# A change to a kernel

A Trainium2 kernel in Tile. Each change is traced through the code before it is run; then its result is given, and at the end why.

## The inputs

From the reference program:

~~~python
D_MODEL = 2048
BATCH = 1
SEQ = 1024
DEPTH = 1
DEC_BATCH = 8
DEC_SEQ = 16
PAST_LEN = 1024
CHUNK = 64
Q_BLOCK = 128
D_MIX = D_MODEL
D_POOL = D_MIX // 2
POOL_WINDOWS = (2, 4, 8, 16)
N_POOL_GROUPS = len(POOL_WINDOWS)
POOL_GROUP = D_POOL // N_POOL_GROUPS
POOL_HIST = max(POOL_WINDOWS) - 1
N_HEADS = 8
D_NOPE = 128
D_ROPE = 64
D_V = 128
D_MLA = N_HEADS * D_V
Q_RANK = D_MODEL // 4
KV_RANK = D_MODEL // 8
D_PLE = 256
ROPE_THETA = 10000.0
EPS = 1e-6
ATTN_SCALE = (D_NOPE + D_ROPE) ** -0.5
NEG_INF = -1e30
D_IN = 2 * D_POOL + Q_RANK + KV_RANK + D_ROPE + D_MLA
SPLIT_IDX = (D_POOL, 2 * D_POOL, 2 * D_POOL + Q_RANK, 2 * D_POOL + Q_RANK + KV_RANK,
             2 * D_POOL + Q_RANK + KV_RANK + D_ROPE)
kernel_name = 'hymba_pool_mla_streaming_step'
_drawn_inputs = setup_inputs
def setup_inputs(seed: int = 0) -> dict:
    key = jax.random.key(seed)
    ks = jax.random.split(key, 32)
    f32 = jnp.float32
    def nrm(k, shape, scale=1.0):
        return jax.random.normal(k, shape, f32) * scale
    def gain(k, n):
        return 1.0 + 0.1 * jax.random.normal(k, (DEPTH, n), f32)
    return {
        'x_prompt': nrm(ks[0], (BATCH, SEQ, D_MODEL)),
        'x_sample': nrm(ks[1], (DEC_BATCH, DEC_SEQ, D_MODEL)),
        'cache_ckv': nrm(ks[2], (DEPTH, DEC_BATCH, PAST_LEN, KV_RANK)),
        'cache_krope': nrm(ks[3], (DEPTH, DEC_BATCH, PAST_LEN, D_ROPE)),
        'state_pool': nrm(ks[4], (DEPTH, DEC_BATCH, POOL_HIST, D_POOL)),
        'p_prompt': nrm(ks[5], (DEPTH, BATCH, SEQ, D_PLE)),
        'p_sample': nrm(ks[6], (DEPTH, DEC_BATCH, DEC_SEQ, D_PLE)),
        'norm_g': gain(ks[7], D_MODEL),
        'w_in': nrm(ks[8], (DEPTH, D_MODEL, D_IN), D_MODEL ** -0.5),
        'q_norm_g': gain(ks[9], Q_RANK),
        'w_uq': nrm(ks[10], (DEPTH, Q_RANK, N_HEADS * (D_NOPE + D_ROPE)), Q_RANK ** -0.5),
        'kv_norm_g': gain(ks[11], KV_RANK),
        'w_ukv': nrm(ks[12], (DEPTH, KV_RANK, N_HEADS * (D_NOPE + D_V)), KV_RANK ** -0.5),
        'q_nope_g': gain(ks[13], D_NOPE),
        'q_rope_g': gain(ks[14], D_ROPE),
        'k_nope_g': gain(ks[15], D_NOPE),
        'k_rope_g': gain(ks[16], D_ROPE),
        'w_pool': nrm(ks[17], (DEPTH, N_POOL_GROUPS, POOL_GROUP, POOL_GROUP), POOL_GROUP ** -0.5),
        'pool_scale': gain(ks[18], D_POOL),
        'w_out': nrm(ks[19], (DEPTH, D_MIX, D_MODEL), D_MIX ** -0.5),
        'ple_norm_g': gain(ks[20], D_MODEL),
        'w_ple_gate': nrm(ks[21], (DEPTH, D_MODEL, D_MODEL), D_MODEL ** -0.5),
        'b_ple_gate': nrm(ks[22], (DEPTH, D_MODEL), 0.01),
        'w_ple': nrm(ks[23], (DEPTH, D_PLE, D_MODEL), D_PLE ** -0.5),
    }
def setup_inputs(seed=0):
    import zlib
    import numpy as np
    out = dict(_drawn_inputs(seed))
    spreads = {}
    factors = {'cache_ckv': 3.057,
     'cache_krope': 5.722,
     'q_norm_g': 8.0,
     'q_nope_g': 8.0,
     'q_rope_g': 8.0,
     'k_nope_g': 8.0,
     'ple_norm_g': 3.262,
     'b_ple_gate': 53.412}
    for name, (base, spread) in spreads.items():
        noise = np.random.default_rng([zlib.crc32(name.encode()), seed]).standard_normal(out[name].shape)
        drawn = base * np.exp(spread * noise) if base else spread * noise
        out[name] = __import__('jax').numpy.asarray(drawn.astype(out[name].dtype))
    for name, factor in factors.items():
        out[name] = (out[name] * factor).astype(out[name].dtype)
    return out
~~~

## The kernel

This version passes the check below. Parts that the changes do not touch are left out, as marked.

~~~python
from contextlib import ExitStack
import concourse.bass as bass
from concourse import mybir
F32 = mybir.dt.float32
F32R = mybir.dt.float32r
I32 = mybir.dt.int32
AF = mybir.ActivationFunctionType
ALU = mybir.AluOpType
AX = mybir.AxisListType
PSUM = bass.MemoryType.PSUM
DRAM = bass.MemoryType.DRAM
D = 2048
# ... lines 13 to 15 left out
NTOK = SEQ + NB * NS
P = 128
KT = D // P
TB = 384
NT = NTOK // TB
HIST = 15
H = 8
DN = 128
DR = 64
QR = 512
KVR = 256
# ... lines 27 to 31 left out
GAINS = (("norm_g", KT), ("ple_norm_g", KT), ("q_norm_g", 4), ("kv_norm_g", 2), ("b_ple_gate", KT), ("pool_scale", 8),
         ("q_nope_g", 1), ("k_nope_g", 1))
class K:
    def __init__(self, tc, io):
        self.tc, self.nc, self.io = tc, tc.nc, io
        self.n = 0
        self.queue = []
    def later(self, gen):
        if next(gen, self) is not self:
            self.queue.append(gen)
    def tick(self):
        self.queue = [g for g in self.queue if next(g, self) is not self]
    def name(self, s):
        self.n += 1
        return f"{s}_{self.n}"
    def t(self, pool, shape, tag, dt=F32, **kw):
        return pool.tile(shape, dt, tag=tag, name=self.name(tag), **kw)
    def split(self, hi, lo, src, scale=None, eng=None):
        nc = self.nc
        eng = eng or nc.vector
        if scale is None:
            nc.scalar.activation(hi, src, AF.Copy)
            eng.tensor_tensor(lo, src, hi, ALU.subtract)
        else:
            nc.scalar.activation(hi, src, AF.Copy, scale=scale)
            eng.scalar_tensor_tensor(lo, src, scale, hi, ALU.mult, ALU.subtract)
    def mm3(self, out, sh, sl, mh, ml, start, stop):
# ... lines 59 to 61 left out
        self.last = mm(out, sh, ml, start=False, stop=stop)
    def rsqrt(self, pool, y, v, tag):
# ... lines 64 to 66 left out
        ve.tensor_scalar(y.bitcast(I32), v.bitcast(I32), -0.5, RSQRT_SEED, ALU.mult, ALU.add)
        for _ in range(3):
            ve.tensor_tensor(a[:], y, y, ALU.mult)
            ve.scalar_tensor_tensor(a[:], a[:], -0.5, v, ALU.mult, ALU.mult)
            ve.scalar_tensor_tensor(y, a[:], 1.5, y, ALU.add, ALU.mult)
    def spread(self, pool, ps, out, r):
        nc = self.nc
        n = r.shape[1]
        rb = self.t(pool, [P, n, P], "sq")
# ... lines 76 to 78 left out
        nc.scalar.activation(out[:], ps[:, :n * P], AF.Copy)
def load_w(k, wp, src, chunks=range(KT // WKC), scales=None, bufs=5):
    nc = k.nc
    out = {}
    for c in chunks:
        raw = k.t(wp, [P, WKC, P], "wraw", bufs=3)
        nc.sync.dma_start(raw[:], src[:, c * WKC:(c + 1) * WKC, :])
        hi = k.t(wp, [P, WKC, P], "wh", F32R, bufs=bufs)
        lo = k.t(wp, [P, WKC, P], "wl", F32R, bufs=bufs)
        if scales is None:
            k.split(hi[:], lo[:], raw[:])
        else:
            for j in range(WKC):
                kt = c * WKC + j
                k.split(hi[:, j, :], lo[:, j, :], raw[:, j, :], scales[:, kt:kt + 1])
        out[c] = (hi, lo)
    return out
def project(k, ps, w, xh, xl, kts=range(KT)):
# ... lines 97 to 100 left out
class Quick:
    def __init__(self, k, wp, tp, ep, bank):
        self.k, self.wp, self.tp, self.ep, self.bank = k, wp, tp, ep, bank
        self.tail = lambda: None
    def raw(self, src, c):
        raw = self.k.t(self.wp, [P, 8, P], "wraw", bufs=3)
        self.k.nc.sync.dma_start(raw[:], src[:, 8 * c:8 * c + 8, :])
        return raw
    def hl(self, src, a=0, b=8):
        out = [self.k.t(self.wp, [P, 8, P], f"w{x}", F32R, bufs=5) for x in "hl"]
        self.k.split(out[0][:, a:b], out[1][:, a:b], src[:, a:b])
        return out
    def sums(self, src, c, rest):
        k, nc = self.k, self.k.nc
        sub = nc.vector.tensor_tensor
        r0, r1 = [self.raw(s, c) for s in src]
        w0 = self.hl(r0)
        a = k.t(self.tp, [P, 8, P], "wt", bufs=2)
        sub(a[:, :4], r1[:, :4], r0[:, :4], ALU.subtract)
        sub(a[:, 4:], r1[:, 4:], a[:, :4], ALU.subtract)
        w12 = self.hl(a)
        b = k.t(self.tp, [P, 8, P], "wt", bufs=2)
        sub(b[:, :4], r1[:, 4:], r1[:, :4], ALU.subtract)
        sub(b[:, 4:], r0[:, 4:], a[:, 4:], ALU.subtract)
        w34 = self.hl(b)
        w1 = self.hl(r1, 0 if rest else 4)
        return {1: (w0, 0), 2: (w0, 4), 5: (w12, 0), 6: (w12, 4), 7: (w34, 0), 4: (w34, 4), 3: (w1, 4),
                "rest": ((w0, 0), (w1, 0))}
    def product(self, ps, x, w, start, n=4):
        mm = self.k.nc.tensor.matmul
        (h, l), o = w
        for j in range(n):
            xh, xl = x[j]
            sh, sl = h[:, o + j, :], l[:, o + j, :]
            kw = dict(skip_group_check=not start)
            mm(ps, sh, xh[:], start=start and j == 0, stop=False, **kw)
            mm(ps, sl, xh[:], start=False, stop=False, **kw)
# ... lines 138 to 181 stand in the diff
    tc, nc, io = k.tc, k.nc, k.io
    es, left, xs, hs, ls = [ExitStack() for _ in range(5)]
    wp = es.enter_context(tc.tile_pool(name="p1w", bufs=1, side="right", reuse_waits="tile"))
    xp = es.enter_context(tc.tile_pool(name="p1x", bufs=1, side="right", reuse_waits="tile"))
    op = left.enter_context(tc.tile_pool(name="p1o", bufs=1, reuse_waits="tile"))
    hp = hs.enter_context(tc.tile_pool(name="p1h", bufs=1, reuse_waits="tile"))
    rp = xs.enter_context(tc.tile_pool(name="p1r", bufs=1, reuse_waits="tile"))
    pp = es.enter_context(tc.tile_pool(name="p1m", bufs=1, space=PSUM, reuse_waits="tile"))
    def bank():
        return k.t(pp, [P, 512], "mm", bufs=6)
    def aux_bank():
# ... lines 193 to 202 stand in the diff
    nc.scalar.activation(k.ones[:], k.ones[:], AF.Copy)
    R = k.t(hp, [P, 2 * TB], "R")
# ... lines 205 to 223 stand in the diff
    begun = set()
# ... lines 225 to 235 stand in the diff
        v = k.t(pool, [P, n], f"fv{n}")
# ... lines 237 to 243 stand in the diff
    def step(n=1):
# ... lines 245 to 262 stand in the diff
    def normalise():
        k.tick()
        for c in (0, 4, 1, 5, 2, 6, 3, 7):
            nc.vector.scalar_tensor_tensor(rows[c][:], rows[c][:], k.norm_g[:, c:c + 1], R[:], ALU.mult, ALU.mult)
    A = {}
    def put(n, j, src):
        hl = [k.t(op, [P, TB], f"{n}_{j}{x}", F32R) for x in "hl"]
        k.split(hl[0][:], hl[1][:], src)
        A[n, j] = hl
    def operands(j, a11, a12, a21, a22, s, put):
        sub = nc.vector.tensor_tensor
        put("11", j, a11)
        sub(s, a21, a22, ALU.add)
        put("S1", j, s)
        sub(s, s, a11, ALU.subtract)
        put("S2", j, s)
        put("12", j, a12)
        sub(a12, a12, s, ALU.subtract)
        put("S4", j, a12)
        sub(a21, a11, a21, ALU.subtract)
        put("S3", j, a21)
        put("22", j, a22)
    def first_operands(j):
        x, y = rows[j], rows[j + 4]
        operands(j, x[:, :TB], y[:, :TB], x[:, TB:], y[:, TB:], k.t(rp, [P, TB], "s")[:], put)
# ... lines 288 to 294 stand in the diff
    for i in range(EARLY):
        w, wn = wn, qk.hl(qk.raw(src[i + 1], 0)) if i + 1 < EARLY else None
        e = bank()[:, :TB]
        qk.product(e, X, (w, 0), True, 8)
        step(2)
        keep(i, 2, e, None)
    step(len(steps))
    xs.close()
    ap = hs.enter_context(tc.tile_pool(name="p1n", bufs=1, reuse_waits="tile"))
    qk.tp = es.enter_context(tc.tile_pool(name="p1t", bufs=1, side="right", reuse_waits="tile"))
    ep = qk.ep = es.enter_context(tc.tile_pool(name="p1e", bufs=1, side="right", reuse_waits="tile"))
    k.later(factors(ep, R2, 3, D))
    def key_weights(c):
        raw = k.t(wp, [P, 8, P], "wraw", bufs=3)
        nc.sync.dma_start(raw[:, :, :DR], io["w_kr"][:, 8 * c:8 * c + 8, :])
        hl = k.t(wp, [P, 8, P], "wh", F32R, bufs=5)
        k.split(hl[:, :, :DR], hl[:, :, DR:], raw[:, :, :DR])
        neg = k.t(wp, [P, 8, P], "wl", F32R, bufs=5)
        nc.vector.tensor_scalar_mul(neg[:, :4, :], hl[:, :4, :], -1.0)
# ... lines 314 to 319 stand in the diff
            for j in range(n):
                for y in range(2):
                    mm(ps, w[:, o + j, :], x[j][y][:], start=start and j + y == 0, stop=j + y == n,
                       skip_group_check=not start)
        def x(n):
            return [A[n, j] for j in range(4)]
        z, y, e = [bank()[:, :TB] for _ in range(3)]
        part(z, w, 0, x("11"), True)
# ... lines 328 to 344 stand in the diff
            c = 8 + 4 * h + j
            nc.sync.dma_start(a[i][:], io["xT"][t][:, c, :])
            nc.vector.scalar_tensor_tensor(a[i][:], a[i][:], k.norm_g[:, c:c + 1], R[:, t * TB:(t + 1) * TB],
                                           ALU.mult, ALU.mult)
        operands(j, *[x[:] for x in a], k.t(ap, [P, TB], "as")[:],
                 lambda n, j, s: nc.sync.dma_start(sc["sums"][:, 4 * OPS.index(n) + j, :], s))
    OPS = ("11", "S2", "12", "S1", "S3", "22", "S4")
    pairs = range(KR // 2)
    def chunk(c, prior, done, between, pairs=pairs):
        def weights(m):
# ... lines 355 to 372 stand in the diff
            raw = k.t(ap, [P, TB], f"a{j}")
            nc.sync.dma_start(raw[:], sc["sums"][:, 4 * OPS.index(n) + j, :])
            put(n, j, raw[:])
    hs.close()
    X = [last_block(1, j) for j in range(8)]
    def prior(i, t):
        q = k.t(ep, [P, TB], "q", bufs=3)
        nc.sync.dma_start(q[:], sc["part1"][t][:, i, :])
        return q
# ... lines 382 to 395 stand in the diff
        if kind in ("gp", "gm"):
            nc.scalar.activation(o[:], o[:], AF.Silu)
        nc.sync.dma_start(sc[kind][t][:, n, :], o[:])
        if kind not in ("ckv", "cq"):
            return
        if (kind, t) not in acc:
            acc[kind, t] = [k.t(lp, [P, TB], f"acc{t}"), 2 if kind == "ckv" else 4]
            nc.scalar.activation(acc[kind, t][0][:], o[:], AF.Square)
        else:
            sq = k.t(lp, [P, 3, P], "sq")
            nc.scalar.activation(sq[:].rearrange("p a b -> p (a b)"), o[:], AF.Square)
            nc.vector.tensor_tensor(acc[kind, t][0][:], acc[kind, t][0][:], sq[:].rearrange("p a b -> p (a b)"), ALU.add)
        acc[kind, t][1] -= 1
        if not acc[kind, t][1]:
            k.later(latent_factor(kind, t, acc[kind, t][0]))
    def ticks(m, i):
        k.tick()
    lp = ls.enter_context(tc.tile_pool(name="p1c", bufs=1, side="right", reuse_waits="tile"))
# ... lines 414 to 420 stand in the diff
    ls.close()
# ... lines 422 to 437 stand in the diff
    qk.pair(2 * last, 2 * last + 1, A, None, W, prior, finish, lambda i: mixer(last, i))
    qk.tail()
    left.close()
# ... lines 441 to 448 stand in the diff
def rope_tables(k, pool, tcos, tsin, gain2, scale):
    nc, io = k.nc, k.io
    g = k.t(pool, [P, 2, DR], "ropeg")
    nc.sync.dma_start(g[:], gain2.partition_broadcast(P))
    nc.sync.dma_start(tcos[:], io["rope_cos"])
    nc.sync.dma_start(tsin[:], io["rope_sin"])
    for tab, i in ((tcos, 0), (tsin, 1)):
        gb = g[:, i:i + 1, :].to_broadcast([P, 9, DR])
        nc.vector.scalar_tensor_tensor(tab[:], tab[:], float(scale), gb, ALU.mult, ALU.mult)
def rotate(k, out, xn, tmp, c, s, eng):
    h = DR // 2
    eng.tensor_tensor(tmp[..., :h], xn[..., h:], s[..., :h], ALU.mult)
    eng.tensor_tensor(tmp[..., h:], xn[..., :h], s[..., h:], ALU.mult)
    eng.tensor_tensor(xn, xn, c, ALU.mult)
    eng.tensor_tensor(out, xn, tmp, ALU.add)
def rope_key(k, lp, aux_bank, x, kc, ks, t, sc):
    nc = k.nc
    yield
    a = aux_bank()
# ... lines 468 to 470 left out
    hl = k.t(lp, [P, 3, P], "krhl")
    nc.scalar.activation(hl[:], av, AF.Copy)
    kr = k.t(lp, [P, 3, DR], "kr")
    nc.vector.tensor_tensor(kr[:], hl[:, :, :DR], hl[:, :, DR:], ALU.add)
    tmp = k.t(lp, [P, 3, DR], "krt")
    nc.vector.tensor_tensor(tmp[:], kr[:], kr[:], ALU.mult)
    v = k.t(lp, [P, 3], "krv")
    r = k.t(lp, [P, 3], "krr")
    nc.vector.tensor_reduce(v[:], tmp[:], AX.X, ALU.add)
    nc.vector.tensor_scalar(v[:], v[:], 1.0 / DR, EPS, ALU.mult, ALU.add)
    k.rsqrt(lp, r[:], v[:], "krs")
    nc.vector.tensor_tensor(kr[:], kr[:], r[:].unsqueeze(2).to_broadcast([P, 3, DR]), ALU.mult)
    o = k.t(lp, [P, 3, 2, DR], "kro")
# ... lines 484 to 487 left out
    yield
    yield
    b = aux_bank()
    for j in range(3):
        nc.tensor.transpose(b[:, j * P:(j + 1) * P], o[:, j, :, :].rearrange("p a c -> p (a c)"), k.ident[:])
    e = k.t(lp, [P, TB], "ev")
# ... lines 494 to 503 stand in the diff
        k.nc.sync.dma_start(raw, k.io["w_pool"][g])
        self.wh = k.t(pp, [P, 2, 256], "pwh", F32R)
        self.wl = k.t(pp, [P, 2, 256], "pwl", F32R)
        k.split(self.wh[:], self.wl[:], raw)
    def window(self, u, n, out, w, lead=()):
        k, pp, nc = self.k, self.pp, self.k.nc
        L = n + HIST
        shape = [P] + list(lead) + [L]
        cur = u
        step = 1
        i = 0
# ... lines 515 to 521 stand in the diff
        nc.vector.scalar_tensor_tensor(out, cur[..., HIST:], 1.0 / w, u[..., HIST:], ALU.mult, ALU.subtract)
        return cur
    def tile(self, ct, t):
        k, pp, nc, io = self.k, self.pp, self.k.nc, self.k.io
        src = self.sc["u"]
        g, c2 = divmod(ct, 2)
        w = 2 << g
        d = k.t(pp, [P, TB], "d")
        n = TB if t < NT - 1 else SEQ - TB * (NT - 1)
        u = k.t(pp, [P, HIST + TB], "u")
        if t == 0:
            nc.gpsimd.memset(u[:, :HIST], 0.0)
        else:
            nc.sync.dma_start(u[:, :HIST], src[t - 1][:, ct, TB - HIST:])
        nc.sync.dma_start(u[:, HIST:], src[t][:, ct, :])
        s = self.window(u[:, :HIST + n], n, d[:, :n], w)
        if t == 0:
            m = w - 1
            x = k.t(pp, [P, 16], "head")
            nc.vector.tensor_tensor(x[:, :m], s[:, HIST:HIST + m], self.inv[:, :m], ALU.mult)
            nc.vector.tensor_tensor(d[:, :m], x[:, :m], u[:, HIST:HIST + m], ALU.subtract)
        if t == NT - 1:
            nc.sync.dma_start(io["npool"][ct][:, 0, :], u[:, n:n + HIST])
            us = k.t(pp, [P, NB, HIST + NS], "us")
            nc.sync.dma_start(us[:, :, :HIST], io["state_pool"][ct])
# ... lines 547 to 560 stand in the diff
            for c in range(2):
                k.mm3(ps[:, :TB], self.wh[:, c, sl], self.wl[:, c, sl], hl[c][0][:], hl[c][1][:], c == 0, c == 1)
            nc.vector.scalar_tensor_tensor(gate[:], ps[:, :TB], k.pool_scale[:, n:n + 1], gate[:], ALU.mult, ALU.mult)
            nc.sync.dma_start(sc["mixp"][t][:, n, :], gate[:])
def consts(k):
    nc, io, cp = k.nc, k.io, k.cp
    n = io["gains"].shape[1]
    g = k.t(cp, [P, n], "gains")
    nc.sync.dma_start(g[:], io["gains"])
    o = 0
    for nm, w in GAINS:
        setattr(k, nm, g[:, o:o + w])
        o += w
    k.ident = k.t(cp, [P, P], "ident")
class Embed:
    def __init__(self, k, es, sc, banks, bufs=2):
        self.k, self.sc, self.banks, self.bufs = k, sc, banks, bufs
        self.at = None
        self.pl = es.enter_context(k.tc.tile_pool(name="p5a", bufs=1, side="right", reuse_waits="tile"))
        self.pp = es.enter_context(k.tc.tile_pool(name="p5p", bufs=1, space=PSUM, reuse_waits="tile"))
    def block(self, t, cts=range(KT), bank=None):
        k, nc, io, pl = self.k, self.k.nc, self.k.io, self.pl
        if t != self.at:
# ... lines 584 to 586 left out
            for c in range(2):
                raw = k.t(pl, [P, TB], "raw")
                nc.scalar.dma_start(raw[:], io["pT"][t][:, c, :])
                k.split(self.ph[:, c, :], self.pl_[:, c, :], raw[:])
        for ct in cts:
            raw = k.t(pl, [P, 2, P], "wraw", bufs=4)
            nc.scalar.dma_start(raw[:], io["w_ple"][ct])
            wh = k.t(pl, [P, 2, P], "wh", F32R, bufs=self.bufs)
            wl = k.t(pl, [P, 2, P], "wl", F32R, bufs=self.bufs)
            k.split(wh[:], wl[:], raw[:])
            ps = bank() if bank and ct % 3 else k.t(self.pp, [P, 512], "p", bufs=self.banks)
            for c in range(2):
                k.mm3(ps[:, :TB], wh[:, c, :], wl[:, c, :], self.ph[:, c, :], self.pl_[:, c, :], c == 0, c == 1)
            ev = k.t(pl, [P, TB], "ev", bufs=2)
            nc.vector.tensor_copy(ev[:], ps[:, :TB])
            nc.scalar.dma_start(self.sc["ple"][t][:, ct, :], ev[:])
class Shared:
    def __init__(self, k):
        self.left = ExitStack()
        pl = self.left.enter_context(k.tc.tile_pool(name="mid", bufs=1, reuse_waits="tile"))
        self.wkh = k.t(pl, [P, 2, H * DN], "wkh", F32R)
        self.wkl = k.t(pl, [P, 2, H * DN], "wkl", F32R)
    def late(self, k, es):
# ... lines 610 to 614 left out
        self.cnw = [k.t(pr, [P, KVR + 2], f"cnw{x}", F32R) for x in "hl"]
        for tl, v in zip(self.cnw, (1.0, 0.0)):
            k.nc.scalar.activation(tl[:, KVR:], k.ones[:, :2], AF.Copy, scale=v)
def phase2(k, sc, sh, fill):
    tc, nc, io = k.tc, k.nc, k.io
    NQ = H * NS
    es = ExitStack()
    pl = es.enter_context(tc.tile_pool(name="p2a", bufs=1, reuse_waits="tile"))
    def bank(tag):
        return k.t(pp, [P, 512], tag, bufs=5 if tag == "pb" else 2)
    def raw_w(shape, src):
        raw = k.t(pl, shape, "raw", bufs=2)
        nc.sync.dma_start(raw[:], src)
        return raw
    def latent(nm, j, n, g, sfx="", bufs=2):
        t, cols = blk(j)
        pool = pl if nm == "ckv" and not sfx else pq
        raw = k.t(pool, [P, n, P], "raw" + nm + sfx, bufs=bufs if nm == "ckv" else 1)
# ... lines 633 to 635 left out
        for i in range(n):
            nc.vector.scalar_tensor_tensor(raw[:, i, :], raw[:, i, :], g[:, i:i + 1], s[:], ALU.mult, ALU.mult)
        hi = k.t(pool, [P, n, P], nm + "h" + sfx, F32R, bufs=bufs)
        lo = k.t(pool, [P, n, P], nm + "l" + sfx, F32R, bufs=bufs)
        k.split(hi[:], lo[:], raw[:])
        if nm == "ckv":
# ... lines 642 to 645 left out
    def load_kv(c):
        sl = slice((c % 2) * 512, (c % 2 + 1) * 512)
        w = (wk, wv)[c // 2]
        k.split(w[0][:, :, sl], w[1][:, :, sl], raw_w([P, 2, 512], io["w_kv"][:, :, c * 512:(c + 1) * 512])[:])
    load_kv(0)
    ckv = {0: latent("ckv", 0, 2, k.kv_norm_g)}
    for c in range(1, 4):
        load_kv(c)
    ckv[1] = latent("ckv", 1, 2, k.kv_norm_g)
    gqk = k.t(pl, [P, 1], "gqk")
    nc.vector.scalar_tensor_tensor(gqk[:], k.q_nope_g, float(SCALE), k.k_nope_g, ALU.mult, ALU.mult)
    def inv_norms(*xs):
        v = k.t(pw, [P, len(xs), H], f"v{len(xs)}", bufs=2)
        r = k.t(pw, [P, len(xs), H], f"r{len(xs)}", bufs=2)
        for i, x in enumerate(xs):
            dim = x.shape[2]
            sq = k.t(pw, [P, H, dim], "sq")
            if dim == DN:
                for h in range(H):
                    nc.scalar.activation(sq[:, h, :], x[:, h, :], AF.Square, accum_out=v[:, i, h:h + 1])
            else:
                nc.scalar.activation(sq[:], x, AF.Square)
                nc.vector.tensor_reduce(v[:, i, :], sq[:], AX.X, ALU.add)
            nc.vector.tensor_scalar(v[:, i, :], v[:, i, :], 1.0 / dim, EPS, ALU.mult, ALU.add)
# ... lines 670 to 675 left out
    def keys(j):
        ch, cl, _ = ckv[j]
        kn = k.t(pw, [P, H, DN], "kn")
        vv = k.t(pw, [P, H, DN], "vv")
        for c in range(4):
# ... lines 681 to 686 left out
            src = ps[:].rearrange("p (h d) -> p h d", h=4)
# ... lines 688 to 703 left out
    def queries(j):
        ch, cl, _ = cq[j]
# ... lines 706 to 738 left out
    def hl(tag, shape, src):
        hi, lo = k.t(pw, shape, tag + "h", F32R), k.t(pw, shape, tag + "l", F32R)
        k.split(hi[:], lo[:], src)
        return hi, lo
# ... lines 743 to 752 left out
    def own_keys(c8):
# ... lines 754 to 766 left out
        for c in range(2):
# ... lines 768 to 771 left out
            sq = k.t(pw, [P, 4, DN], "sq")
# ... lines 773 to 794 left out
        raw = k.t(pl, [P, H, P], "raw", bufs=2)
# ... lines 796 to 800 left out
    pp = es.enter_context(tc.tile_pool(name="p2p", bufs=1, space=PSUM, reuse_waits="tile"))
    pq = es.enter_context(tc.tile_pool(name="p2c", bufs=1, reuse_waits="tile"))
    pw = es.enter_context(tc.tile_pool(name="p2b", bufs=1, reuse_waits="tile"))
# ... lines 804 to 809 left out
    ckv[8] = latent("ckv", 8, 2, k.kv_norm_g, "8", 1)
# ... lines 811 to 817 left out
    def query_steps(j):
        _, qn, qr = queries(j)
# ... lines 820 to 842 left out
        ckv[j], cq[j] = latent("ckv", j, 2, k.kv_norm_g), latent("cq", j, 4, k.q_norm_g)
# ... lines 844 to 854 left out
def out_units(k, pl, pp, wp, sc):
    nc, io = k.nc, k.io
    mix = [(k.t(pl, [P, 8, TB], f"M{t}h", F32R), k.t(pl, [P, 8, TB], f"M{t}l", F32R)) for t in range(NT)]
# ... lines 858 to 863 left out
    def units():
        w = load_w(k, wp, io["w_out"][0], range(2), bufs=4)
        for ct in range(KT):
            wn = load_w(k, wp, io["w_out"][ct + 1], range(2), bufs=4) if ct + 1 < KT else None
# ... lines 868 to 877 left out
def attend_prompt(k, sc):
    tc, nc, io = k.tc, k.nc, k.io
    es, left = ExitStack(), ExitStack()
    pl = left.enter_context(tc.tile_pool(name="p3a", bufs=1, reuse_waits="tile"))
# ... lines 882 to 903 left out
        raw = k.t(pl, [P, HW], "raw", bufs=4)
# ... lines 905 to 911 left out
    class Head:
        def __init__(self, h, first):
            self.h = h
            self.parts = [first]
            self.pts = {}
            self.gate = k.t(wl, [P, SEQ], "gate")
            self.out = k.t(wl, [P, SEQ], "out")
            for t in range(NT):
                n = min(TB, SEQ - t * TB)
                nc.sync.dma_start(self.gate[:, t * TB:t * TB + n], sc["gm"][t][:, h, :n])
# ... lines 922 to 954 left out
        def values(self, i):
            o = k.t(pp, [P, 256], "o", bufs=1)
            last = 2 * i + 1
# ... lines 958 to 972 left out
    wp = es.enter_context(tc.tile_pool(name="w", bufs=1, side="right", reuse_waits="tile"))
    fs = ExitStack()
    fp = fs.enter_context(tc.tile_pool(name="p3f", bufs=1, side="right", reuse_waits="tile"))
    pp = fs.enter_context(tc.tile_pool(name="p3p", bufs=1, space=PSUM, reuse_waits="tile"))
# ... lines 977 to 1001 left out
    for _ in units:
# ... lines 1003 to 1010 left out
def attend_samples(k, sc, sh, between, fill):
    tc, nc, io = k.tc, k.nc, k.io
    es = ExitStack()
    bp = es.enter_context(tc.tile_pool(name="p4w", bufs=1, side="right", reuse_waits="tile"))
    kp = tc.tile_pool(name="p4k", bufs=1, reuse_waits="tile")
    kb = kp.__enter__()
    pp = es.enter_context(tc.tile_pool(name="p4p", bufs=1, space=PSUM, reuse_waits="tile"))
# ... lines 1018 to 1032 left out
        raw = k.t(kb, [P, 2, HK * P], "raw", bufs=2)
# ... lines 1034 to 1044 left out
    def scores(b, f, l, q, ch, cl, ks):
# ... lines 1046 to 1048 left out
        for j in range(HK):
# ... lines 1050 to 1060 left out
            sq = k.t(kb, [P, H * DN], "sq", bufs=2)
# ... lines 1062 to 1137 left out
    with tc.issue_after(sh.last.ins):
        fill(lambda: k.t(pp, [P, 3, 512], "k", bufs=2)[:, 0, :])
    gate = k.t(bp, [P, H, P], "gate")
    nc.sync.dma_start(gate[:], sc["gm"][NT - 1][:, :, TB - P:])
    for g in range(4):
        raw = k.t(bp, [P, 2, 2 * DN], "raw", bufs=2)
# ... lines 1144 to 1146 left out
        k.split(wvh[:], wvl[:], raw[:])
        ps = k.t(pp, [P, 3, 512], "k", bufs=2)[:, 0, :2 * P].rearrange("p (a q) -> p a q", a=2)
        for i in range(2):
# ... lines 1150 to 1153 left out
            k.split(ph[:], pl_[:], pv[:, :, h, :, :].rearrange("p r b s -> p r (b s)"))
            for rt in range(2):
                k.mm3(ps[:, i, :], wvh[:, rt, hs], wvl[:, rt, hs], ph[:, rt, :], pl_[:, rt, :], rt == 0, rt == 1)
        gs = gate[:, 2 * g:2 * g + 2, :]
        nc.vector.tensor_tensor(gs, ps, gs, ALU.mult)
        nc.sync.dma_start(sc["mixm"][NT - 1][:, 2 * g:2 * g + 2, TB - P:], gs)
    es.close()
    yield
def phase5(k, sc, wp):
    tc, nc, io = k.tc, k.nc, k.io
    es = ExitStack()
    ep = es.enter_context(tc.tile_pool(name="p6e", bufs=1, reuse_waits="tile"))
    ms = ExitStack()
    mp = ms.enter_context(tc.tile_pool(name="p6m", bufs=1, reuse_waits="tile"))
    def bank():
        return k.t(pp, [P, 512], "mm", bufs=7)
    def ev():
        return k.t(ep, [P, TB], "ev", bufs=5)
    def block(pool, t, tag, n):
        return k.t(pool, [P, n, TB], f"{tag}{t}h", F32R), k.t(pool, [P, n, TB], f"{tag}{t}l", F32R)
    def fill(b, c, src):
        raw = ev()
        nc.sync.dma_start(raw[:], src)
        k.split(b[0][:, c, :], b[1][:, c, :], raw[:])
    mix = [block(mp, t, "M", KT // 2) for t in range(NT)]
    for t in range(NT):
        for c in range(KT // 2):
            fill(mix[t], c, sc["mixm"][t][:, c, :])
    yield
    pp = es.enter_context(tc.tile_pool(name="p6p", bufs=1, space=PSUM, reuse_waits="tile"))
    ap = es.enter_context(tc.tile_pool(name="p6a", bufs=1, side="right", reuse_waits="tile"))
    res = [block(ap, t, "A", KT) for t in range(NT - 1)]
    acc = [k.t(ep, [P, TB], f"R{t}") for t in range(NT)]
    half = range(KT // 2, KT)
    def w_out(ct):
        return load_w(k, wp, io["w_out"][ct], (2, 3), bufs=4)
    def w_gate(ct):
        return load_w(k, wp, io["w_ple_gate"][ct], scales=k.ple_norm_g, bufs=4)
    w = w_out(0)
    for ct in range(KT):
        wn = w_out(ct + 1) if ct + 1 < KT else None
        for t in range(NT):
            ps = bank()
            project(k, ps[:, :TB], w, *mix[t], half)
            h = ev()
            nc.sync.dma_start(h[:], sc["hp"][t][:, ct, :])
            nc.vector.tensor_tensor(h[:], ps[:, :TB], h[:], ALU.add)
            if t < NT - 1:
                k.split(res[t][0][:, ct, :], res[t][1][:, ct, :], h[:])
            else:
                nc.sync.dma_start(sc["h"][:, ct, :], h[:])
            if ct == 0:
                nc.scalar.activation(acc[t][:], h[:], AF.Square)
            else:
                sq = k.t(ep, [P, TB], "sq")
                nc.scalar.activation(sq[:], h[:], AF.Square)
                nc.gpsimd.tensor_tensor(acc[t][:], acc[t][:], sq[:], ALU.add)
        w = wn
    ms.close()
    w = w_gate(0)
    lp = es.enter_context(tc.tile_pool(name="p6l", bufs=1, reuse_waits="tile"))
    res.append(block(lp, NT - 1, "A", KT))
    for c in range(KT):
        fill(res[-1], c, sc["h"][:, c, :])
    R = acc
    for t in range(NT):
        a = k.t(pp, [P, 512], "aux")
        for j in range(3):
            nc.tensor.matmul(a[:, j:j + 1], acc[t][:, j * P:(j + 1) * P], k.ones[:, :1], start=True, stop=True)
        v = k.t(ep, [P, 3], "v", bufs=2)
        r = k.t(ep, [P, 3], "r", bufs=2)
        nc.vector.tensor_scalar(v[:], a[:, :3], 1.0 / D, EPS, ALU.mult, ALU.add)
        k.rsqrt(ep, r[:], v[:], "rs")
        k.spread(ep, k.t(pp, [P, 512], "aux"), R[t], r)
    for ct in range(KT):
        wn = w_gate(ct + 1) if ct + 1 < KT else None
        for t in range(NT):
            hi, lo = res[t]
            ps = bank()
            project(k, ps[:, :TB], w, hi, lo)
            e, g = ev(), ev()
            nc.sync.dma_start(e[:], sc["ple"][t][:, ct, :])
            h = ev()
            nc.gpsimd.tensor_tensor(h[:], hi[:, ct, :], lo[:, ct, :], ALU.add)
            nc.vector.tensor_tensor(g[:], ps[:, :TB], R[t][:], ALU.mult)
            nc.scalar.activation(g[:], g[:], AF.Sigmoid, bias=k.b_ple_gate[:, ct:ct + 1])
            nc.vector.tensor_tensor(g[:], g[:], e[:], ALU.mult)
            nc.vector.tensor_tensor(g[:], g[:], h[:], ALU.add)
            nc.sync.dma_start(io["yT"][ct][:, t, :], g[:])
        w = wn
    es.close()
    yield
# ... lines 1246 to 1252 stand in the diff
    sc["sums"] = k.t(dp, [P, 28, TB], "sums")
    sc["h"] = k.t(dp, [P, KT, TB], "h2")
    sc["kT"] = k.t(dp, [H, DN, SEQ], "kT")
    sc["v"] = k.t(dp, [H, P, 8, DN], "v")
    sc["qT"] = k.t(dp, [H, DN, SEQ], "qT")
    sc["qrT"] = k.t(dp, [H, DR, NTOK], "qrT")
    return sc
def layer(tc, io):
    k = K(tc, io)
    with tc.tile_pool(name="dram", bufs=1, space=DRAM) as dp, tc.tile_pool(name="const", bufs=1) as cp:
        sc = scratch(dp, k)
# ... lines 1264 to 1267 left out
        with ExitStack() as es:
# ... lines 1269 to 1279 left out
            samples = attend_samples(k, sc, shared, between, lambda bank: embed.block(2, bank=bank))
# ... lines 1281 to 1285 left out
        wp = next(prompt)
        last = phase5(k, sc, wp)
        next(last)
        next(prompt)
        next(last)
        next(prompt)
def layouts(np, i):
# ... lines 1293 to 1295 left out
    o["xT"] = c(x.reshape(NT, TB, KT, P).transpose(0, 3, 2, 1))
    o["xN"] = c(x.reshape(9, P, D))
    p = np.concatenate([i["p_prompt"].reshape(SEQ, 256), i["p_sample"].reshape(NB * NS, 256)])
    o["pT"] = c(p.reshape(NT, TB, 2, P).transpose(0, 3, 2, 1))
    w = i["w_in"][0]
    kr = 2048 + QR + KVR
    wn = np.concatenate([w[:, :kr], w[:, kr + DR:]], axis=1)
# ... lines 1303 to 1307 left out
    o["w_in"] = tiles(wn)
# ... lines 1309 to 1311 left out
    kv = i["w_ukv"][0].reshape(KVR, H, 2, DN)
# ... lines 1313 to 1315 left out
    o["gains"] = np.concatenate([cols(i[n]) for n, _ in GAINS], axis=1)
# ... lines 1317 to 1321 left out
    o["cache_n"] = c(ck.reshape(NB, 8, P, KVR).transpose(0, 2, 1, 3))
# ... lines 1323 to 1326 left out
    inv = (10000.0 ** (-np.arange(0, DR, 2) / DR)).astype(np.float32)
    ang = (pos[:, None] * inv[None, :]).astype(np.float64)
# ... lines 1329 to 1335 left out
_OUTS = {"yT": (KT, P, NT, TB), "ckvT": (NT, P, 2, TB), "krope": (P, 9, DR), "npool": (8, P, 9, HIST)}
def results(np, r):
    c = np.ascontiguousarray
    y = r["yT"].transpose(2, 3, 0, 1).reshape(NTOK, D)
    ckv = r["ckvT"].transpose(0, 3, 2, 1).reshape(NTOK, KVR)
    kr = r["krope"].transpose(1, 0, 2).reshape(NTOK, DR)
    pool = r["npool"].transpose(2, 3, 0, 1).reshape(9, HIST, 8 * P)
    return (c(y[:SEQ].reshape(1, SEQ, D)), c(y[SEQ:].reshape(NB, NS, D)),
            c(ckv[:SEQ].reshape(1, 1, SEQ, KVR)), c(kr[:SEQ].reshape(1, 1, SEQ, DR)), c(pool[:1].reshape(1, 1, HIST, 8 * P)),
            c(ckv[SEQ:].reshape(1, NB, NS, KVR)), c(kr[SEQ:].reshape(1, NB, NS, DR)),
            c(pool[1:].reshape(1, NB, HIST, 8 * P)))
def kernel(**inputs):
# ... lines 1348 to 1350 left out
    from concourse.bass_utils import run_bass_kernel_spmd
    arrays = layouts(np, {n: np.asarray(a) for n, a in inputs.items()})
    nc = bacc.Bacc("TRN2", target_bir_lowering=False, num_devices=1)
    io = {n: nc.dram_tensor(n, a.shape, F32, kind="ExternalInput").ap() for n, a in arrays.items()}
    for n, s in _OUTS.items():
        io[n] = nc.dram_tensor(n, s, F32, kind="ExternalOutput").ap()
# ... lines 1357 to 1360 left out
~~~

## The check

Each version is built for the chip and then run in the instruction-level simulator with its race detector on. The run must end, and the outputs must be finite and agree with the reference within bounds. A version can fail by a data race, a semaphore race, a deadlock, NaN or inf, wrong values, a read of memory that it has not written, or a refusal by the build. The simulator fills memory that was never written with NaN and refuses most reads of bytes that still belong to an earlier tile. Tile gives a tile its slot at its first write; tiles of one tag take their slots in the order in which the code first writes them, while other ready work may be reordered; a deadlock over slots is found when the kernel is built.

## Change 1, to the kernel above

~~~diff
--- before.py
+++ after.py
@@ -138,44 +138,62 @@
             self.k.last = mm(ps, sh, xl[:], start=False, stop=j == n - 1, **kw)
     def pair(self, c0, c1, A, X, W, prior, done, between):
         k, nc, ep = self.k, self.k.nc, self.ep
-        def plus(q, s):
-            if q is None:
-                return s
-            nc.vector.tensor_tensor(q[:], q[:], s[:], ALU.add)
-            return q
-        def bank():
-            return self.bank()[:, :TB]
+        add = nc.vector.tensor_tensor
+        def bank(*i):
+            ps = self.bank()[:, :TB]
+            if prior and i:
+                nc.scalar.activation(ps, prior(*i)[:], AF.Copy)
+            return ps
+        def tile(n, bufs=1):
+            return k.t(ep, [P, TB], n, bufs=bufs)
         def x(n):
             return [A[n, j] for j in range(4)]
-        a, b = bank(), bank()
+        start = not prior
+        a, b = bank(), bank(c0, 1)
+        q = prior and prior(c0, 0)
         self.product(a, x("11"), W[1], True)
-        s1 = k.t(ep, [P, TB], "s1", bufs=2)
+        s1 = tile("s1", 2)
         nc.scalar.activation(s1[:], a, AF.Copy)
-        self.product(b, x("S2"), W[6], True)
-        u2 = k.t(ep, [P, TB], "u2", bufs=2)
-        nc.vector.tensor_tensor(u2[:], b, s1[:], ALU.add)
+        d = bank(c1, 1)
+        self.product(b, x("S2"), W[6], start)
+        u2 = tile("u2", 2)
+        add(u2[:], b, s1[:], ALU.add)
         self.tail()
         between(0)
+        e = [X and bank(c0, 2)]
         self.product(a, x("12"), W[2], False)
-        done(c0, 0, a, prior(c0, 0))
-        d = bank()
-        self.product(d, x("S1"), W[5], True)
+        done(c0, 0, a, q)
+        self.product(d, x("S1"), W[5], start)
         between(1)
+        e.append(X and bank(c1, 2))
         self.product(b, x("S3"), W[7], False)
-        u3 = k.t(ep, [P, TB], "u3")
-        nc.vector.tensor_tensor(u3[:], b, s1[:], ALU.add)
-        done(c1, 1, d, plus(prior(c1, 1), u3))
+        u3 = tile("u3")
+        add(u3[:], b, s1[:], ALU.add)
+        if prior:
+            done(c1, 1, d, u3)
+        else:
+            v22 = tile("q", 3)
+            add(v22[:], d, u3[:], ALU.add)
         if X:
             for i, ct in enumerate((c0, c1)):
                 between(2 + i)
-                e = bank()
-                self.product(e, X, W["rest"][i], True, 8)
-                done(ct, 2, e, prior(ct, 2))
+                self.product(e[i], X, W["rest"][i], start, 8)
+                done(ct, 2, e[i], None)
+        if prior:
+            q = prior(c1, 0)
+            add(u2[:], u2[:], q[:], ALU.add)
         def tail():
             self.product(b, x("22"), W[4], False)
-            done(c0, 1, b, plus(prior(c0, 1), s1))
-            self.product(d, x("S4"), W[3], False)
-            done(c1, 0, d, plus(prior(c1, 0), u2))
+            if prior:
+                done(c0, 1, b, s1)
+                self.product(d, x("S4"), W[3], False)
+                done(c1, 0, d, u2)
+            else:
+                v21 = done(c0, 1, b, s1)
+                self.product(d, x("S4"), W[3], False)
+                done(c1, 1, v21, v22, ALU.subtract)
+                add(u2[:], u2[:], v22[:], ALU.subtract)
+                done(c1, 0, d, u2)
             self.tail = lambda: None
         self.tail = tail
 def phase1(k, sc):
@@ -193,10 +211,10 @@
         return k.t(pp, [P, 512], "aux", bufs=2)
     first = {"u": 0, "gp": 8, "cq": 16, "ckv": 20, "gm": 22}
     kinds = [("ckv", i) for i in range(2)] + [("cq", i) for i in range(4)]
-    kinds += [(n, i) for n in ("gp", "u", "gm") for i in range(8)]
+    kinds += [(n, i) for n in ("u", "gp", "gm") for i in range(8)]
     src = [io["w_in"][first[n] + i] for n, i in kinds]
     KR = len(kinds)
-    EARLY = 16
+    EARLY = 22
     qk = Quick(k, wp, None, None, bank)
     k.ones = k.t(k.cp, [P, P], "ones")
     nc.vector.memset(k.ones[:], 1.0)
@@ -205,19 +223,20 @@
     R2 = k.t(xp, [P, TB], "R2")
     def o_tile():
         return k.t(xp, [P, TB], "o", bufs=3)
-    def keep(i, t, ps, q):
+    def keep(i, t, ps, q, op=ALU.add):
         o = o_tile()
         if q is None:
             nc.scalar.activation(o[:], ps, AF.Copy)
         else:
-            nc.vector.tensor_tensor(o[:], ps, q[:], ALU.add)
+            nc.vector.tensor_tensor(o[:], q[:], ps, op)
         nc.sync.dma_start(sc["part1"][t][:, i, :], o[:])
+        return o[:]
     def last_block(c, j):
         i = 8 * c + j
-        raw = o_tile()
-        nc.sync.dma_start(raw[:], io["xT"][2][:, i, :])
+        raw = (o_tile() if c else k.t(rp, [P, 2 * TB], f"x{j}"))[:, :TB]
+        nc.sync.dma_start(raw, io["xT"][2][:, i, :])
         hl = [k.t(xp, [P, TB], f"X{j}{x}", F32R) for x in "hl"]
-        k.split(hl[0][:], hl[1][:], raw[:], k.norm_g[:, i:i + 1])
+        k.split(hl[0][:], hl[1][:], raw, k.norm_g[:, i:i + 1])
         if c == 0:
             squares(R2, raw, raw)
         return hl
@@ -225,11 +244,11 @@
     def squares(acc, raw, sq):
         if id(acc) not in begun:
             begun.add(id(acc))
-            nc.scalar.activation(acc[:], raw[:], AF.Square)
+            nc.scalar.activation(acc[:], raw, AF.Square)
         else:
-            nc.scalar.activation(sq[:], raw[:], AF.Square)
-            nc.vector.tensor_tensor(acc[:], acc[:], sq[:], ALU.add)
-    def factors(pool, acc, n, dim):
+            nc.scalar.activation(sq, raw, AF.Square)
+            nc.vector.tensor_tensor(acc[:], acc[:], sq, ALU.add)
+    def factors(pool, acc, n, dim, wait=1):
         a = aux_bank()
         for j in range(n):
             nc.tensor.matmul(a[:, j:j + 1], acc[:, j * P:(j + 1) * P], k.ones[:, :1], start=True, stop=True)
@@ -237,7 +256,8 @@
         r = k.t(pool, [P, n], f"fr{n}")
         nc.vector.tensor_scalar(v[:], a[:, :n], 1.0 / dim, EPS, ALU.mult, ALU.add)
         k.rsqrt(pool, r[:], v[:], f"frs{n}")
-        yield
+        for _ in range(wait):
+            yield
         for j in range(0, n, 3):
             k.spread(pool, aux_bank(), acc[:, j * P:(j + 3) * P], r[:, j:j + 3])
     steps = []
@@ -245,18 +265,22 @@
         for _ in range(n):
             if steps:
                 steps.pop(0)()
-    w0 = qk.raw(src[0], 0)
-    consts(k)
-    X = [last_block(0, 0)]
-    wn = qk.hl(w0)
-    X += [last_block(0, j) for j in range(1, 8)]
+    raw = k.t(wp, [P, 8, P], "wraw", bufs=3)
+    wn = [k.t(wp, [P, 8, P], f"w{x}", F32R, bufs=5) for x in "hl"]
+    X = []
+    for a, b in ((0, 1), (1, 2), (2, 4), (4, 8)):
+        nc.sync.dma_start(raw[:, a:b, :], src[0][:, a:b, :])
+        if a == 0:
+            consts(k)
+        k.split(wn[0][:, a:b], wn[1][:, a:b], raw[:, a:b])
+        X += [last_block(0, j) for j in range(a, b)]
     nc.sync.dma_start(k.ident[:], io["ident"])
     rows = []
     def row(c):
         raw = k.t(rp, [P, 2 * TB], f"x{c}" if c < 8 else "xs", bufs=1 if c < 8 else 2)
         for t in range(2):
             nc.scalar.dma_start(raw[:, t * TB:(t + 1) * TB], io["xT"][t][:, c, :])
-        squares(R, raw, k.t(rp, [P, 2 * TB], "sq") if c < 8 else raw)
+        squares(R, raw[:], (k.t(rp, [P, 2 * TB], "sq") if c < 8 else raw)[:])
         rows.append(raw)
     def norms():
         k.later(factors(rp, R, 6, D))
@@ -288,7 +312,7 @@
     def square_rest(i):
         raw = o_tile()
         nc.sync.dma_start(raw[:], io["xT"][2][:, i, :])
-        squares(R2, raw, raw)
+        squares(R2, raw[:], raw[:])
     steps += [lambda c=c: row(c) for c in range(16)] + [norms, normalise]
     steps += [lambda j=j: first_operands(j) for j in range(4)]
     steps += [lambda i=i: square_rest(i) for i in range(8, 16)]
@@ -314,6 +338,7 @@
         return hl, neg
     def key(c, prior, done):
         w, neg = key_weights(c)
+        q = [prior and prior(KR, t) for t in range(3)]
         mm = nc.tensor.matmul
         def part(ps, w, o, x, start):
             n = len(x)
@@ -328,17 +353,14 @@
         s1 = k.t(ep, [P, TB], "s1", bufs=2)
         nc.scalar.activation(s1[:], z, AF.Copy)
         part(z, w, 4, x("12"), False)
-        done(KR, 0, z, prior(KR, 0))
+        done(KR, 0, z, q[0])
         part(y, neg, 0, x("S3"), True)
         part(y, w, 4, x("22"), False)
-        q = prior(KR, 1)
-        if q is None:
-            q = s1
-        else:
-            nc.vector.tensor_tensor(q[:], q[:], s1[:], ALU.add)
-        done(KR, 1, y, q)
+        if prior:
+            nc.vector.tensor_tensor(s1[:], q[1][:], s1[:], ALU.add)
+        done(KR, 1, y, s1)
         part(e, w, 0, X, True)
-        done(KR, 2, e, prior(KR, 2))
+        done(KR, 2, e, q[2])
     def second_operands(j):
         a = [k.t(ap, [P, TB], f"a{i}") for i in range(4)]
         for i, (t, h) in enumerate(((0, 0), (0, 1), (1, 0), (1, 1))):
@@ -355,18 +377,17 @@
             return qk.sums(src[2 * m:2 * m + 2], c, c or 2 * m >= EARLY)
         W = weights(pairs[0])
         for m in pairs:
+            if m == 2:
+                key(c, prior, done)
             Wn = weights(m + 1) if m + 1 in pairs else None
             qk.pair(2 * m, 2 * m + 1, A, X if c or 2 * m >= EARLY else None, W, prior, done, lambda i: between(m, i))
             W = Wn
-    def none(i, t):
-        return None
     def prepare(m, i):
         if i == 1 and m in (3, 5, 7, 9):
             second_operands((m - 3) // 2)
         if i == 0:
             k.tick()
-    key(0, none, keep)
-    chunk(0, none, keep, prepare)
+    chunk(0, None, keep, prepare)
     qk.tail()
     for n in OPS:
         for j in range(4):
@@ -382,14 +403,16 @@
     acc = {}
     def latent_factor(kind, t, a):
         yield
-        yield from factors(lp, a, 3, KVR if kind == "ckv" else QR)
+        yield from factors(lp, a, 3, KVR if kind == "ckv" else QR, 3)
         nc.sync.dma_start(sc["s_" + kind][t][:], a[:])
     def finish(i, t, ps, q):
         kind, n = kinds[i] if i < KR else ("kr", 0)
         o = o_tile()
-        nc.vector.tensor_tensor(o[:], ps, q[:], ALU.add)
+        if q is not None:
+            nc.vector.tensor_tensor(o[:], ps, q[:], ALU.add)
+            ps = o[:]
         if t == 2:
-            nc.vector.tensor_tensor(o[:], o[:], R2[:], ALU.mult)
+            nc.vector.tensor_tensor(o[:], ps, R2[:], ALU.mult)
         if kind == "kr":
             k.later(rope_key(k, lp, aux_bank, o, kc, ks, t, sc))
             return
@@ -414,7 +437,6 @@
     kc = k.t(lp, [P, 9, DR], "kc")
     ks = k.t(lp, [P, 9, DR], "ks")
     rope_tables(k, lp, kc, ks, io["k_rope_g2"], 1.0)
-    key(1, prior, finish)
     chunk(1, prior, finish, ticks, range(6))
     while k.queue:
         k.tick()
@@ -422,16 +444,17 @@
     mp = es.enter_context(tc.tile_pool(name="p1p", bufs=1, side="right", reuse_waits="tile"))
     inv = k.t(mp, [P, 16], "inv")
     nc.sync.dma_start(inv[:], io["inv_cnt"])
-    pool = Pool(k, mp, aux_bank, inv, sc, wp, o_tile)
+    pool = Pool(k, mp, aux_bank, inv, sc, wp)
     def mixer(m, i):
-        if m >= 8 and i == 0:
-            g = m - 8
+        if i == 0 and m < 11:
+            for ct in {6: (0, 1, 2), 7: (3, 4), 8: (5,), 9: (6,), 10: (7,)}[m]:
+                steps.extend([lambda ct=ct, t=t: pool.tile(ct, t) for t in range(NT)])
+        if i == 0 and m > 8:
+            g = m - 9
             if g < 4:
                 steps.append(lambda: pool.weights(g))
-                for t in range(NT):
-                    steps.extend([lambda c=c, t=t: pool.tile(2 * g + c, t) for c in range(2)])
-                    steps.append(lambda t=t: pool.mix(g, t))
-        step(3)
+                steps.extend([lambda t=t: pool.mix(g, t) for t in range(NT)])
+        step(2 if i < 2 else 1)
     chunk(1, prior, finish, mixer, range(6, KR // 2 - 1))
     last = KR // 2 - 1
     W = qk.sums(src[2 * last:], 1, True)
@@ -441,8 +464,9 @@
     yield
     for i in range(2):
         e = bank()[:, :TB]
-        qk.product(e, X, W["rest"][i], True, 8)
-        finish(2 * last + i, 2, e, prior(2 * last + i, 2))
+        nc.scalar.activation(e, prior(2 * last + i, 2)[:], AF.Copy)
+        qk.product(e, X, W["rest"][i], False, 8)
+        finish(2 * last + i, 2, e, None)
         step(len(steps))
     es.close()
     yield
@@ -494,10 +518,9 @@
     nc.scalar.activation(e[:], b[:, :TB], AF.Copy)
     nc.sync.dma_start(sc["krT2"][t][:], e[:])
 class Pool:
-    def __init__(self, k, pp, aux_bank, inv, sc, wp, tile_o):
+    def __init__(self, k, pp, aux_bank, inv, sc, wp):
         self.k, self.pp, self.aux, self.inv, self.sc = k, pp, aux_bank, inv, sc
-        self.wp, self.tile_o = wp, tile_o
-        self.hl = [None, None]
+        self.wp = wp
     def weights(self, g):
         k, pp = self.k, self.pp
         raw = k.t(self.wp, [P, 8, P], "wraw", bufs=3)[:, :4, :].rearrange("p (a b) c -> p a (b c)", a=2)
@@ -515,7 +538,7 @@
         while step < w:
             nxt = k.t(pp, shape, f"s{i % 2}")
             a = 2 * step - 1
-            nc.gpsimd.tensor_tensor(nxt[..., a:L], cur[..., a:L], cur[..., a - step:L - step], ALU.add)
+            nc.vector.tensor_tensor(nxt[..., a:L], cur[..., a:L], cur[..., a - step:L - step], ALU.add)
             cur = nxt
             step *= 2
             i += 1
@@ -547,14 +570,19 @@
             nc.vector.tensor_copy(us[:, :, HIST:], u[:, HIST + n:].rearrange("p (b s) -> p b s", b=NB))
             self.window(us[:], NS, d[:, n:].rearrange("p (b s) -> p b s", b=NB), w, (NB,))
             nc.sync.dma_start(io["npool"][ct][:, 1:, :], us[:, :, NS:])
-        self.hl[c2] = [k.t(pp, [P, TB], f"d{x}{c2}", F32R) for x in "hl"]
-        k.split(*[x[:] for x in self.hl[c2]], d[:])
+        nc.sync.dma_start(self.sc["d"][t][:, ct, :], d[:])
     def mix(self, g, t):
         k, pp, nc, sc = self.k, self.pp, self.k.nc, self.sc
-        hl = self.hl
+        hl = []
+        for c in range(2):
+            raw = k.t(pp, [P, TB], "d")
+            nc.sync.dma_start(raw[:], sc["d"][t][:, 2 * g + c, :])
+            d = [k.t(pp, [P, TB], f"d{x}{c}", F32R) for x in "hl"]
+            k.split(d[0][:], d[1][:], raw[:])
+            hl.append(d)
         for o in range(2):
             n = 2 * g + o
-            gate = self.tile_o()
+            gate = k.t(pp, [P, TB], "ev")
             nc.sync.dma_start(gate[:], sc["gp"][t][:, n, :])
             ps = self.aux()
             sl = slice(o * P, (o + 1) * P)
@@ -1246,7 +1274,7 @@
 def scratch(dp, k):
     sc = {}
     for n, w in (("ckv", 2), ("cq", 4), ("gp", 8), ("gm", 8), ("mixp", 8), ("mixm", 8), ("hp", KT), ("ple", KT),
-                 ("u", 8), ("part1", 31)):
+                 ("u", 8), ("d", 8), ("part1", 31)):
         sc[n] = [k.t(dp, [P, w, TB], f"{n}{t}") for t in range(NT)]
     for n in ("s_ckv", "s_cq", "krT2"):
         sc[n] = [k.t(dp, [P, TB], f"{n}{t}") for t in range(NT)]
~~~

### Trace

1. The diff in order.
- `pair`: PSUM tiles (tag "mm", 6 slots) for b, d and e are seeded by a ScalarE copy of `prior`. `start = not prior`. Chunk 0 now stores differences in `part1`.
- `kinds`: order becomes u, gp, gm. `EARLY` goes from 16 to 22.
- `keep`: gains `op`, returns `o[:]`. `last_block(0, j)` uses "x{j}" in `rp`. `squares` takes APs.
- `factors`: gains `wait`. The first weight tile is loaded in four slices.
- `key`: fetches three "q" tiles first, and is called at m == 2.
- `finish`: accepts `q` None. `latent_factor` waits 3.
- `mixer`, `Pool`: new schedule, d goes through DRAM `sc["d"]`, gate is tag "ev" in `mp`, window sums move to VectorE.

2. Is the algebra of the differences right? Chunk 0 stores v21 = b+s1 at (c0,1). `done(c1, 1, v21, v22, ALU.subtract)` makes `keep` compute `q - ps` = v22−v21. (c1,0) holds d+u2−v22 = v12−v22.
Chunk 1 seeds b with v21, so u2 and u3 both carry v21. d is seeded with v22−v21. (c1,1) = d+u3 carries (v22−v21)+v21 = v22. (c0,1) = b+s1 carries v21. (c1,0): d carries v22−v21, u2 carries v21 plus `prior(c1, 0)` = v12−v22, total v12. (c0,0) adds q once. All four blocks close.

3. Does a matmul with start False add onto a ScalarE seed? The Trainium skill's PSUM page says engine writes leave the has_written bits alone, and a matmul without first_mm adds only where the bit is set. Every printed user of "mm" in `phase1` (early `product(..., True, 8)`, chunk-0 products, `part(..., True)`) writes 384 columns over 128 partitions, so any slot used once has its bits set over exactly the columns seeded. Nothing with a narrower start shares the tag; "aux" is separate. Chunk 0 and the 22 early products rotate through the slots before chunk 1; a slot never touched before a seed would be the exception, and the printed code gives no reason for one. The seed has fp32 output, legal for ScalarE into PSUM.

4. Is any "mm" wait circular? Prior mode, first-write order: b (seed), a, d, with b', d' of the earlier pair pending: 5 of 6. Then `self.tail()` frees b', d'; e0, e1 make 5. At `key`: b', d', z, y, e = 5. In the last pair `X` is None, so `e` holds None and is not used. Closed.

5. Tag "q", 3 slots. In a pair, only `prior(c0, 0)` is held beyond the next fetch. `key` holds three, and no pending tail holds one in prior mode. In chunk 0, v22 is held to the tail and `key` takes none. Tag "o": v21 plus the next tile, 2 of 3. "s1": the pending pair's plus key's, 2 of 2; key's is freed by `done(KR, 1, y, s1)` before the next pair needs one.

6. "wh"/"wl", 5 slots, at m = 2. Pair 1's tail still needs w34 and w1. Pair 2's w0, w12, w34 fill the other three; its w1 and then key's tile need two more. Those come from the tail's `product(b, x("22"), W[4], False)` and `product(d, x("S4"), W[3], False)`, traced after `key`. Do these depend on key? They need only A, the old weights, and b', d' whose earlier readers (u3, then `done(c1, 1, d, u3)` or v22) precede key. They allocate nothing, so they are ready and can be scheduled ahead. `Wn = weights(m + 1)` before pair m already requires the same kind of reordering on ScalarE. No cycle.

7. Could wait=3 tie "acc{t}" and "sq" (one slot each in `lp`) into a cycle? The ckv generators are queued at the end of pair 0 and in pair 0's tail, run in pair 1. Ticks of pair 1: between(0) reaches yield 1, between(1) yield 2, between(2) yield 3, between(3) does `spread` and the DMA. The first cq addition that takes "sq" is `done(3, 2)`, after between(3). So the spreads' "sq" tiles come first; cq's first squares merely wait for the ckv "acc" tiles. The three "o" tiles held meanwhile are not needed by the spreads. A single further yield would have put "sq" in the other order; here it closes.
"fr3", one slot, with three generators: L2's spread frees r for L1; aux has two slots, one held by L0's statistic, the other free for that spread. It proceeds.

8. `rope_key` holds three "o" tiles from `key`. Pair 2's between(0) traces the stage that consumes x (its exact lines are left out); pair 1's tail `done` waits for those slots, and that stage needs only aux and `lp` tags. "kro" is freed at between(2), before the cq factors are queued in pair 3. The queue is drained by `while k.queue` before `ls.close()`, and m = 2 lies in `range(6)`, so `lp` is still open.

9. `finish` with None: only t == 2 calls pass it, and `nc.vector.tensor_tensor(o[:], ps, R2[:], ALU.mult)` writes o. Key's t = 2 passes q[2], and ps becomes o. Closed.

10. Start-up: `consts(k)` runs at a == 0 before `last_block` reads `k.norm_g`. Slices 0:1, 1:2, 2:4, 4:8 cover all 8 of raw and wn. X gets 8 entries. Tag "x{j}" has the same shape in `row`, which waits for release. Steps total 16+2+4+8 = 30, all run by 22×2 calls.

11. Pool order. u is index 6 to 13. m = 6 reads ct 0 to 2 (index 8 is finished in pair 5's tail call); m = 7 ct 3, 4 (index 10, tail run in pair 6); m = 8 ct 5 (index 11); m = 9 ct 6 (index 12, tail in pair 7); m = 10 ct 7. Each write is traced first. gp index 14+2g belongs to pair 7+g, its tail runs in 8+g, and mix g is queued at m = 9+g. `steps` is FIFO, so `sc["d"]` is written before `mix` reads it. The dict covers m 6 to 10, guarded by `m < 11`. g runs 0 to 3 at m = 9 to 12, closures are per call.
The window on VectorE has SBUF operands of full partitions: legal. "ev" adds 1.5 KiB; the total cannot be formed.

12. Weighing: no certain fault was found. The riskiest new access is the seeded PSUM accumulation, closed by the earlier full-width start matmuls on every "mm" slot. Next is the key's weight slots, closed by the tail's independent matmuls. The forecast is a pass, with leftover doubt on slot deadlock and space.

Verdict before the run: it passes the check (chance of passing: 77 in 100).

### Result

The version passed the check.

## Why change 1 passed

A near version produced NaN or inf:

~~~text
NonfiniteError: d0_28_87 has 49152 nan elements, 100%
~~~

From that version to this one:

~~~diff
--- before.py
+++ after.py
@@ -449,5 +449,5 @@
         if i == 0 and m < 11:
             for ct in {6: (0, 1, 2), 7: (3, 4), 8: (5,), 9: (6,), 10: (7,)}[m]:
-                steps.extend([lambda t=t: pool.tile(ct, t) for t in range(NT)])
+                steps.extend([lambda ct=ct, t=t: pool.tile(ct, t) for t in range(NT)])
         if i == 0 and m > 8:
             g = m - 9
~~~

The place where the near version broke is the deferred pooling. `mixer` queues closures and `step` runs them only after the queueing loop over `ct` has ended. The line `steps.extend([lambda ct=ct, t=t: pool.tile(ct, t) for t in range(NT)])` binds each `ct` as a default when the lambda is made.

The near version has `lambda t=t: pool.tile(ct, t)`. There `ct` is looked up when the lambda runs, so all nine lambdas from m = 6 see 2, and all six from m = 7 see 4. Slices 2, 4, 5, 6 and 7 of `sc["d"]` are written; 0, 1 and 3 never are. The first read, `sc["d"][t][:, 2 * g + c, :]` at g = 0, t = 0, c = 0, takes slice 0.

The message fits. `d0` is the tag of `sc["d"][0]`. It is the 28th name that `scratch` makes: nine entries of three tiles come before it. 49152 is 128 × 384, one slice, wholly NaN because memory never written is filled with NaN. The deciding rule is Python's late binding of loop variables, seen in the code; the message confirms which tile was left unwritten.

On a chip. No chip run of this version is shown, and a pass in the simulator leaves that open.

The trace in hindsight. The forecast was right. Step 11 decides it: its write-before-read order for `sc["d"]` holds, 9 tile calls at m = 6, 6 at m = 7, 3 each at m = 8 to 10, 24 in all for 8 slices by 3 blocks. Its reason "closures are per call" is given for `g` and holds there, but it does not cover `ct`: at m = 6 one call queues three values of `ct`, and the binding is per lambda, by `ct=ct`, which the step does not check. Step 12 named the seeded accumulation as riskiest and missed this binding.

The pass settles, for this check, the doubts on slot deadlock and space. Step 8 has one false detail: the cq factors are not all queued in pair 3, since the one for t = 2 is queued at the end of pair 2, by `done(5, 2)`; that is still after between(2), so its order holds. Step 8 also rested on left-out lines of `rope_key`; step 3's dismissal of an unused slot was partly a guess, which the pass bears out in the simulator only.

To carry over. Where a change queues lambdas in a loop and runs them later, check that each loop variable is bound as a default, and that every slice of a new scratch tensor is then written before its first read.
